# A change to a kernel

A Trainium2 kernel in raw Bass. Each change is traced through the code before it is run; then its result is given, and at the end why.

## The inputs

From the reference program:

~~~python
D_MODEL = 1024
BATCH = 1
SEQ = 512
DEPTH = 2
CHUNK = 64
N_MIXERS = 4
RMS_EPS = 1e-6
A_HEADS = 16
A_HEAD_DIM = D_MODEL // A_HEADS
A_WIDTH = A_HEADS * A_HEAD_DIM
A_LEFT_CHUNKS = 8
A_BAND = (A_LEFT_CHUNKS + 1) * CHUNK
A_MAX_REL = 256
A_REL_SIZE = (CHUNK - 1) + A_MAX_REL + 1
SG_FF = 6 * D_MODEL
SG_HALF = SG_FF // 2
SG_GROUPS = 8
SG_WINDOW = 128
GLA_HEADS = 4
GLA_KEY_WIDTH = D_MODEL // 2
GLA_VALUE_WIDTH = D_MODEL
GLA_DK = GLA_KEY_WIDTH // GLA_HEADS
GLA_DV = GLA_VALUE_WIDTH // GLA_HEADS
GLA_GATE_RANK = 16
GLA_TAU = 16.0
GLA_IN_WIDTH = 2 * GLA_KEY_WIDTH + 2 * GLA_VALUE_WIDTH + GLA_GATE_RANK
SB_HEADS = 16
SB_HEAD_DIM = D_MODEL // SB_HEADS
SB_WIDTH = SB_HEADS * SB_HEAD_DIM
SB_BLOCK = 128
FFN_HIDDEN = 4 * D_MODEL
DEPTH_2 = 1
ATTN_WIDTH = 512
N_HEADS = 8
HEAD_DIM = 64
N_KV_GROUPS = 2
HEADS_PER_GROUP = N_HEADS // N_KV_GROUPS
KV_WIDTH = N_KV_GROUPS * HEAD_DIM
CMP_LEN = 32
CMP_STRIDE = 16
CMP_HIDDEN = 256
SEL_BLOCK = 64
SEL_TOPN = 16
def setup_inputs(seed=0):
    out = dict(first_inputs(seed))
    for name, value in second_inputs(seed + 1).items():
        if name != "x":
            out[name + "_2"] = value
    return out
def setup_inputs(seed=0):
    import zlib
    import numpy as np
    out = dict(_drawn_inputs(seed))
    spreads = {}
    factors = {'norm_mix': 3.529,
     'a_q_gain': 8.0,
     'a_k_gain': 8.0,
     'a_rel_bias': 3.118,
     'b_v_gain': 6.637,
     'b_b_s': 5.618,
     'b_ada_2': 8.0,
     'norm_g_2': 8.0,
     'q_norm_g_2': 8.0,
     'k_cmp_norm_g_2': 21.679,
     'k_slc_norm_g_2': 8.0,
     'k_win_norm_g_2': 8.0,
     'cmp_pos_k_2': 8.0,
     'cmp_pos_v_2': 8.0,
     'cmp_w1_k_2': 6.278,
     'cmp_w2_k_2': 6.613,
     'ssm_a_re_2': 64.0,
     'ssm_a_im_2': 64.0,
     'ssm_log_dt_2': 64.0,
     'ssm_b_re_2': 64.0,
     'ssm_b_im_2': 64.0,
     'ssm_c_re_2': 64.0,
     'ssm_c_im_2': 64.0,
     'glu_w_2': 3.521,
     'glu_b_2': 200.0}
    for name, (base, spread) in spreads.items():
        noise = np.random.default_rng([zlib.crc32(name.encode()), seed]).standard_normal(out[name].shape)
        drawn = base * np.exp(spread * noise) if base else spread * noise
        out[name] = __import__('jax').numpy.asarray(drawn.astype(out[name].dtype))
    for name, factor in factors.items():
        out[name] = (out[name] * factor).astype(out[name].dtype)
    return out
~~~

## The kernel

This version passes the check below. Parts that the changes do not touch are left out, as marked.

~~~python
import concourse.bass as bass
from concourse import mybir
from concourse.alu_op_type import AluOpType as ALU
from contextlib import ExitStack
import math
F32 = mybir.dt.float32
F32R = mybir.dt.float32r
ACT = mybir.ActivationFunctionType
AX = mybir.AxisListType
P = 128
T = 512
D = 1024
KT = D // P
TT = T // P
HT = T // 2
SLAB = 2048
# ... lines 17 to 36 left out
S_HZ = S_HCV + 3
S_HGLU = S_HZ + 3
S_HOUT = S_HGLU + 1
N_SLABS = S_HOUT + 4
H_SLABS = 0, 1, 2, 3, 4, 13, 6, 7, 14, 9, 10, 5, 8, 11, 12, (16, 0), (18, 0), 15, (16, 1), (18, 1)
# ... lines 42 to 48 stand in the diff
A_HEADS, HD = 16, 64
A_EARLY = 3
SG_HALF, SG_GROUPS = 3072, 8
H_HEADS, H_GROUPS, N_BR = 8, 2, 3
CMP_N, CMP_PAD = 31, 32
# ... lines 54 to 62 left out
def program(nc, I, out, tab_d, tz_d):
    ctx = ExitStack()
    with ctx:
        sems = {}
        def sem(name):
            if name not in sems:
                sems[name] = ctx.enter_context(nc.semaphore(name))
            return sems[name]
        def sb(name, shape, dt=F32):
            return ctx.enter_context(nc.sbuf_tensor(name, shape, dt))
        ARENA = nc.sbuf_base + 31 & ~31
        placed = [0]
        def at(name, offset, shape, dt=F32):
            size = 4 * math.prod(shape[1:])
            assert ARENA + offset + size <= nc.sbuf_usable_end, (name, offset, size)
            return nc.alloc_sbuf_tensor_at(name, shape, dt, offset=ARENA + offset)
# ... lines 79 to 82 left out
        K = 1024
        placed[0] = 109 * K
        xT = seq("xT", [P, KT, T])
        h_hi = seq("h_hi", [P, KT, T], F32R)
        h_lo = seq("h_lo", [P, KT, T], F32R)
        assert placed[0] == 157 * K
        w_raw = seq("w_raw", [P, 2, SLAB])
        w_hi = seq("w_hi", [P, SLAB], F32R), seq("w_hi1", [P, SLAB], F32R)
        w_lo = seq("w_lo", [P, SLAB], F32R), seq("w_lo1", [P, SLAB], F32R)
        mod = seq("mod", [P, N_ADA])
        mod_b = seq("mod_b", [P, N_ADA])
        mod_s = seq("mod_s", [P, 16])
        norm_g = seq("norm_g", [P, 5, KT])
        mod_a = seq("mod_a", [P, KT])
        ident = seq("ident", [P, P])
        ones = seq("ones", [P, P])
        eps = seq("eps", [P, 1])
        rstd = seq("rstd", [P, 32])
        stat = seq("stat", [P, 32])
        aqk_g = seq("aqk_g", [P, 2])
        bv_g = seq("bv_g", [P, SG_HALF // P])
        neg_max = seq("neg_max", [P, 8])
        row_sum = seq("row_sum", [P, 8])
        row_inv = seq("row_inv", [P, 8])
# ... lines 107 to 118 stand in the diff
        relu2 = at("relu2", 36 * K, [P, 2, T])
        a_qT = at("a_qT", 0, [P, A_HEADS // 2, T])
        a_kT = at("a_kT", 16 * K, [P, A_HEADS // 2, T])
        a_v = at("a_v", 32 * K, [P, TT, D])
        a_qn = at("a_qn", 48 * K, [P, 2, TT, 512])
# ... lines 124 to 236 left out
        ps = [ctx.enter_context(nc.psum_tensor(f"ps{b}", [P, 512], F32)) for b in range(8)]
# ... lines 238 to 244 left out
            def add(self, name, n=1):
                self.at[name] = self.at.get(name, 0) + n
                return self(name)
            def base(self, name):
                return self.at.get(name, 0)
# ... lines 250 to 258 left out
        def ps_of(c):
            return ps[c.base("bank") % 8]
        def wait(eng, name, value):
            if not isinstance(value, int) or value > 0:
                eng.wait_ge(sem(name), value)
        A_WALK = [("p", 0), ("p", 1), ("x", 0), ("p", 2), ("x", 1), ("p", 3), ("x", 2), ("v", 0), ("x", 3)]
        UNITS_A = [(h + par, it) for h in range(0, A_HEADS, 2) for it in range(TT) for par in range(2)]
        UNITS_H = [(i, it, br, g) for i in range(4) for it in range(TT) for br in (1, 2) for g in range(H_GROUPS)]
# ... lines 267 to 279 left out
        U_STEPS = {step: (n // 3, n % 3) for n, step in enumerate((15, 16, 17, 19, 20, 21, 24, 25, 26, 28, 29, 30))}
        CMP_STEPS = {step: (n // 3, n % 3) for n, step in enumerate((6, 9, 13, 23, 27, 31, 35, 38, 41, 46, 50, 57))}
        CMP_ADD = {16 * i + 22: i for i in range(4)}
        ZA_STEP = SIDE_H.starts[1] + 2
        H_USES = sorted([*SIDE_H.starts, KCT_STEP, *U_STEPS, *CMP_STEPS])
        H_READ = len(SIDE_A.starts) + 1 + H_USES.index(SIDE_H.starts[-1]) + 1
        ZA_READ = len(SIDE_A.starts) + 1 + H_USES.index(SIDE_H.starts[1]) + 1
# ... lines 287 to 302 stand in the diff
                    sp.dma_start(w_raw[:, s, :], I["slabs"][i * 2 + s]).then_inc(sem(f"raw_in{s}"), 16)
            for n, slab in enumerate(H_SLABS):
                sp.wait_ge(sem("lo_done"), S_HQ + n - 1)
                if isinstance(slab, int):
                    sp.dma_start(w_raw[:, n % 2, :], I["slabs"][S_HQ + slab]).then_inc(sem(f"raw_in{n % 2}"), 16)
                else:
                    first, half = slab
                    sp.dma_start(w_raw[:, n % 2, :].rearrange("p (s c) -> p s c", s=2),
                                 I["slabs"][S_HQ + first:S_HQ + first + 2, :, D * half:D * half + D].rearrange("s p c -> p s c"))\
                      .then_inc(sem(f"raw_in{n % 2}"), 16)
            for m in range(KT):
                sp.wait_ge(sem("x_final"), m + 1)
                sp.dma_start(out[:, m, :], xT[:, m, :]).then_inc(sem("stored"), 16)
# ... lines 316 to 323 stand in the diff
                for k in range(k0, k1):
# ... lines 325 to 332 stand in the diff
                        gp.wait_ge(sem("s_done"), 2 * TT * (h // 2 - 1))
                    gp.dma_start(a_bias[:, h % 4, :], I["a_bias"][h]).then_inc(sem(f"bias_in{h % 4}"), 16)
                if h >= 2:
                    ada(16 + ADA_QKV + h - 2, 16 + ADA_QKV + h - 1)
            def s5_tables(layer):
                first = 48 if layer == 0 else 2 * ADA_TILES
# ... lines 339 to 341 left out
                for b in range(2):
                    blk, k = 2 * layer + b, first + 2 * b * per
                    if blk % 2:
                        gp.wait_ge(sem("tab_done"), blk)
                    gp.dma_start(s5_in[:], I["s5_in"][blk]).then_inc(sem("s5_in"), 16)
                    gp.dma_start(dsk[:], I["dsk"][blk]).then_inc(sem("s5_in"), 16)
                    ada(k + (2 if b else 0), k + per + early + 2)
                    gp.wait_ge(sem("ktp_done"), blk + 1)
# ... lines 350 to 353 left out
                    gp.wait_ge(sem("tab_done"), blk + 1)
                    gp.dma_start(tab_d[blk], s5_tab[:]).then_inc(sem("s5_stored"), 16)
                    ada(k + per + middle + 2, k + 2 * per + (0 if b else 2))
            gp.wait_ge(sem("slab_used"), S_FFN0)
            s5_tables(0)
            gp.wait_ge(sem("slab_used"), S_BV)
            gp.wait_ge(sem("s5_stored"), 16 * (L + 1) * 2)
            gp.dma_start(b_ws[:], I["b_ws"]).then_inc(sem("bws_in"), 16)
            gp.dma_start(b_bs[:], I["b_bs"][0:1].to_broadcast([P, SG_GROUPS, P])).then_inc(sem("bws_in"), 16)
            ada(64, 2 * ADA_TILES)
            gp.wait_ge(sem("slab_used"), S_FFN1)
            s5_tables(1)
            gp.wait_ge(sem("ada_used"), N_ADA)
# ... lines 367 to 381 left out
        def _(pe):
            c = Count()
            mm = nc.tensor.matmul
            def bank(full=False):
                wait(pe, "acc_free", c("bank", -7))
                b = ps_of(c)
                c.add("bank")
                return b
            def three(o, w, x, start, stop, weights_move=False):
                for n, (a, b) in enumerate(((0, 0), (0, 1), (1, 0))):
                    l, r = (x[a], w[b]) if weights_move else (w[a], x[b])
                    last = mm(o, l, r, start=start and n == 0, stop=stop and n == 2)
                return last
            def slab_t(x, nk=KT, tiles=2, ready=None, first=True, final=True, after=None, banks=None, n=T):
                s = c.base("slab") % 2
                wait(pe, "lo_done", c("slab", 1))
                for m in range(tiles):
                    b = banks[m] if banks else bank()
                    for k in range(nk):
                        if ready and m == 0:
                            pe.wait_ge(sem(ready[0]), c(ready[1], k + 1))
                        cols = slice((k * tiles + m) * P, (k * tiles + m + 1) * P)
                        last = three(b[:, 0:n], (w_hi[s][:, cols], w_lo[s][:, cols]), (x[0](k), x[1](k)),
                                     first and k == 0, final and k == nk - 1)
                    last.then_inc(sem("slab_used" if m == tiles - 1 else "acc_full"), 1)
# ... lines 407 to 414 left out
            def panel_natural():
                bs = [bank() for _ in range(TT)]
                for half in range(2):
                    s = c.base("slab") % 2
                    wait(pe, "lo_done", c("slab", 1))
                    for t in range(TT):
                        ts = slice(t * P, (t + 1) * P)
                        for kk in range(4):
                            k, cols = 4 * half + kk, slice(kk * 512, (kk + 1) * 512)
# ... lines 424 to 426 left out
                            last.then_inc(sem("slab_used"), 1)
                        elif half:
                            last.then_inc(sem("acc_full"), 1)
                    c.add("slab")
            norm_banks = {}
            def reserve(half):
                norm_banks[half] = c.base("bank") + 1, bank(), bank()
            def sums(half):
# ... lines 435 to 438 left out
                for t in range(2):
                    ts = slice(HT * half + t * P, HT * half + (t + 1) * P)
                    mm(b[:, t:t + 1], acc[:, ts], ones[:, 0:1], start=True, stop=False)
                    last = mm(b[:, t:t + 1], sq7[:, ts], ones[:, 0:1], start=False, stop=True)
                last.then_inc(sem("nsum"), 1)
            def spread(half):
                n, _, b = norm_banks[half]
                pe.wait_ge(sem("acc_free"), n)
                for t in range(2):
                    j = 2 * half + t
                    last = mm(b[:, t * P:(t + 1) * P], rstd[:, j:j + 1].to_broadcast([P, P]), ident[:], start=True, stop=True)
                last.then_inc(sem("nbc"), 1)
                c.add("halves")
# ... lines 452 to 457 left out
            def half_tiles(x, half, ready, beside):
                for j in range(2):
                    s = (c.base("slab") + j) % 2
                    wait(pe, "lo_done", c("slab", 1 + j))
                    for m in range(2):
                        b = bank()
                        for k in range(KT):
                            ready(k)
                            cols, ts = slice((k * 2 + m) * P, (k * 2 + m + 1) * P), slice(HT * half, HT * half + HT)
# ... lines 467 to 469 left out
                        last.then_inc(sem("slab_used" if half and m else "acc_full"), 1)
                if half:
                    c.add("slab", 2)
            def tail(x, ready=None):
# ... lines 474 to 476 left out
                def beside(j, m, k):
                    if (j, m, k) == (0, 0, 7):
                        sums(0)
                    if (j, m, k) == (0, 1, 5):
                        spread(0)
                half_tiles(x, 0, lambda k: None, lambda j, m, k: None)
                reserve(0)
                half_tiles(x, 1, lambda k: None, beside)
            def head():
                def beside(j, m, k):
                    if (j, m, k) == (0, 0, KT - 1):
                        sums(1)
                    if (j, m, k) == (0, 1, 5):
                        spread(1)
                reserve(1)
# ... lines 492 to 500 stand in the diff
                        s = (c.base("slab") + j) % 2
                        wait(pe, "lo_done", c("slab", 1 + j))
                        for t in range(2):
                            ts = slice(HT * half + t * P, HT * half + (t + 1) * P)
                            for kk in range(4):
                                k, cols = 4 * j + kk, slice(kk * 512, (kk + 1) * 512)
                                h_ready(half, k)
                                last = three(bs[t][:], (w_hi[s][:, cols], w_lo[s][:, cols]), (h_hi[:, k, ts], h_lo[:, k, ts]),
                                             k == 0, k == KT - 1, weights_move=True)
                            if half and t:
                                last.then_inc(sem("slab_used"), 1)
# ... lines 512 to 518 stand in the diff
                c.add("slab", 2)
                c.add("norms")
            def transposes(src, signal, parts=P):
                b, col = bank(), 0
                for a in src:
                    w = a.shape[0]
                    last = nc.tensor.transpose(b[0:a.shape[-1], col:col + w], a, ident[0:w, 0:w])
# ... lines 526 to 554 left out
                                pe.wait_ge(sem("xo_lo"), i - 1)
# ... lines 556 to 559 left out
                        last.then_inc(sem("o_full"), 1)
# ... lines 561 to 574 left out
                last.then_inc(sem("slab_used" if u % plan.uses == plan.uses - 1 else "acc_full"), 1)
# ... lines 576 to 592 left out
            def ffn():
                hid = tile_of(hid_hi, hid_lo)
                for q in range(QUARTERS):
# ... lines 596 to 600 left out
                        slab_t(H)
                    if q == QUARTERS - 1:
                        tail(hid, ready=("hid_lo_done", "hid"))
                        s5_stage(15)
                    else:
# ... lines 606 to 625 stand in the diff
                    pe.wait_ge(sem("qn_done"), TT * (p + 1))
                    for b in range(4):
                        transposes([a_qn[:, p % 2, t, b * P:(b + 1) * P] for t in range(TT)], "xp_full")
            pe.wait_ge(sem("acc_free"), c("bank"))
            def score_a(u):
                h, it = u
                r = slice(HD * (h % 2), HD * (h % 2) + HD)
# ... lines 633 to 637 left out
            def pair_a(u, k, sl):
                t, cols = u % TT, slice(k * 256, (k + 1) * 256)
                return (ps[7][:, 0:256], (w_hi[sl][:, cols], w_lo[sl][:, cols]),
# ... lines 641 to 684 left out
            for kind in range(2):
                pe.wait_ge(sem("bl_done"), kind + 1)
                b = bank()
                for half in range(2):
                    s = c.base("slab") % 2
                    wait(pe, "lo_done", c("slab", 1))
                    for k in range(KT):
                        cols, j = slice(k * 256, (k + 1) * 256), 8 * half + k
                        last = three(b[0:2 * CMP_PAD, 0:256], (w_hi[s][:, cols], w_lo[s][:, cols]), (bl_hi[:, j, :], bl_lo[:, j, :]),
                                     j == 0, j == 15, weights_move=True)
                    last.then_inc(sem("slab_used"), 1)
# ... lines 696 to 702 left out
            pe.wait_ge(sem("acc_free"), c("bank"))
# ... lines 704 to 813 left out
                last.then_inc(sem("slab_used" if o % 4 == 3 else "acc_full"), 1)
# ... lines 815 to 843 left out
                last.then_inc(sem("slab_used" if m == 3 else "acc_full"), 1)
# ... lines 845 to 858 left out
                          .then_inc(sem("slab_used" if (pair, j) == (1, 1) else "acc_full"), 1)
                c.add("slab")
        @block.scalar
        def _(act):
            c = Count()
            A = nc.scalar.activation
            def split():
                n = c.base("split")
                if c.reg is None and n >= N_SLABS:
                    return
                s = n % 2
                act.wait_ge(sem(f"raw_in{s}"), (c("split", -s) if c.reg is None else c("split", -s)) * 8 + 16)
                wait(act, "slab_used", c("split", -1))
                A(w_hi[s][:], w_raw[:, s, :], ACT.Copy).then_inc(sem("hi_done"), 1)
                c.add("split")
            def full(m, tiles=2):
                if m == tiles - 1:
                    act.wait_ge(sem("slab_used"), c("slab", 1))
                else:
                    act.wait_ge(sem("acc_full"), c.add("full"))
# ... lines 879 to 884 left out
                c.add("bank", tiles)
                c.add("slab")
            def natural(use, begun=False):
                if not begun:
                    split()
                c.add("slab")
                natural_end(use)
# ... lines 892 to 896 left out
            def head_natural(use):
                head()
                c.add("slab")
                for t in range(2):
                    use(t, full(t, TT))
                split()
                for t in range(2, TT):
                    use(t, full(t, TT))
                c.add("slab")
            def square(o, half):
                act.wait_ge(sem("acc_free"), c("bank"))
                i = o if half is None else o + 3 * half
                ts = slice(0, T) if half is None else slice(HT * half, HT * half + HT)
# ... lines 910 to 913 left out
                else:
                    wait(act, "nacc", 9 * (c.base("tails") - 1) + i - 2)
                    to = sq_x[:, i % 2, 0:T if half is None else HT]
                A(to, xT[:, o, ts], ACT.Square).then_inc(sem("nsq"), 1)
            def tail():
# ... lines 919 to 927 left out
                for o in range(4, KT):
                    c.add("bank")
                    c.add("full")
                    if o == KT - 1:
                        A(stat[:, 8:9], eps[:], ACT.Sqrt)
                    square(o, 0)
                root(0)
                high_norm(0, split)
                for o in range(4, KT):
                    c.add("bank")
                    c.add("slab" if o % 2 else "full")
# ... lines 939 to 960 stand in the diff
                split()
                root(1)
                high_norm(1)
            def side(plan, s, place):
                if plan.slab(s):
                    split()
                u = plan.copy(s)
                if u is not None:
                    if u % plan.uses == plan.uses - 1:
                        c.add("slab")
                        act.wait_ge(sem("slab_used"), c("slab"))
                    else:
                        act.wait_ge(sem("acc_full"), c.add("full"))
                    o = place(u)
                    A(o, ps[7][:, 0:o.shape[-1]], ACT.Copy).then_inc(sem("side_free"), 1)
            def u_copy(b, part):
                act.wait_ge(sem("u_full"), 3 * b + part + 1)
                if part < 2:
                    o = U[:, :, 64 * part:64 * part + 64].rearrange("n g (j c) -> n j g c", c=CH)
                    A(o, ps[7][0:NCH, :].rearrange("n (j g c) -> n j g c", j=4, g=8), ACT.Copy).then_inc(sem("side_free"), 1)
                else:
                    A(UT[:, GB * b:GB * b + GB, :], ps[7][:].rearrange("p (g n) -> p g n", n=NCH), ACT.Copy).then_inc(sem("side_free"), 1)
            def attention_a(place):
                for s in range(8 * (KT - 1) + 14):
# ... lines 985 to 990 left out
                            act.wait_ge(sem("o_full"), u // 2 - 1)
                        A(a_pt[:, u % 4, 0:n], ps[3 + u % 2][:, 0:n], ACT.Copy).then_inc(sem("pt_ready"), 1)
                    if s < NUA:
# ... lines 994 to 997 left out
                        A(a_p[:, s % 6, 0:n], a_p[:, s % 6, 0:n], ACT.Exp, bias=neg_max[:, s % 8:s % 8 + 1], scale=-1.0,
                          accum_out=row_sum[:, s % 8:s % 8 + 1]).then_inc(sem("e_done"), 1)
# ... lines 1000 to 1002 left out
                        A(h_hi[:, i, :], a_oT[:, i, :], ACT.Copy).then_inc(sem("xo_hi"), 1)
                    i = (s - 13) // 8
                    if s % 8 == 5 and i >= A_EARLY:
                        act.wait_ge(sem("o_full"), 4 * i + 4)
                        A(h_hi[:, i, :], ps[5 + i % 2][:], ACT.Copy).then_inc(sem("xo_hi"), 1)
# ... lines 1008 to 1031 left out
            def ffn():
                for q in range(QUARTERS):
                    if q == 0:
                        head()
                        for g in range(8):
# ... lines 1037 to 1042 left out
                            A(relu[:, g % 2, 0:HT], b[:, 0:HT], ACT.Relu).then_inc(sem("relu_done"), 1)
# ... lines 1044 to 1066 left out
                            skip_t()
            def high_half(g, behind):
                ts = slice(HT * (g // 4), HT * (g // 4) + HT)
                act.wait_ge(sem("acc_free"), c("bank", -behind))
                A(hid_hi[:, g % 4, ts], relu2[:, g % 2, 0:HT], ACT.Copy).then_inc(sem("hid_hi_done"), 1)
# ... lines 1072 to 1094 stand in the diff
                        wait(act, "a_red", p)
                        act.wait_ge(sem("acc_free"), c("bank"))
                        A(a_sq[:, t, :], a_qn[:, p % 2, t, :], ACT.Square).then_inc(sem("a_sq_done"), 1)
                    natural(square_a, p == 0)
                    act.wait_ge(sem("a_red"), p + 1)
                    A(rstd[:], stat[:], ACT.Sqrt, bias=eps[:], scale=1.0 / HD).then_inc(sem("a_std"), 1)
                elif kind == "v":
                    natural(None)
# ... lines 1103 to 1112 left out
            A(stat[:, 0:TT], stat[:, 0:TT], ACT.Sqrt, bias=eps[:], scale=1.0 / SG_HALF).then_inc(sem("v_std"), 1)
            for ch in range(CHUNKS):
                for s in range(4):
                    split()
                    for m in range(2):
                        b = full(m)
                        wait(act, "acc_free", c("bank", -1))
                        A(b_u[:], b[:], ACT.Gelu).then_inc(sem("bu_done"), 1)
                        c.add("bank")
                        act.wait_ge(sem("acc_free"), c("bank"))
# ... lines 1123 to 1163 left out
            for s in range(NUH + 3):
# ... lines 1165 to 1186 left out
                if s < NUH:
# ... lines 1188 to 1191 left out
                    A(h_p[:, s % 5, 0:n], h_p[:, s % 5, 0:n], ACT.Exp, bias=neg_max[:, s % 8:s % 8 + 1], scale=-1.0,
                      accum_out=row_sum[:, s % 8:s % 8 + 1]).then_inc(sem("hp_ready"), 1)
# ... lines 1194 to 1224 left out
                    act.wait_ge(sem("acc_free"), c("bank", -2))
# ... lines 1226 to 1231 left out
        def _(dve):
            c = Count()
            V = nc.vector
            tt, ts_, stt, cp = V.tensor_tensor, V.tensor_scalar, V.scalar_tensor_tensor, V.tensor_copy
            def step(ins, *more):
                for i in (ins, *more):
                    i.then_inc(sem("dve_step"), 1)
                    c.add("step")
                dve.wait_ge(sem("dve_step"), c("step"))
            def split():
                n = c.base("split")
                if c.reg is None and n >= N_SLABS:
                    return
                s = n % 2
                dve.wait_ge(sem("hi_done"), c("split", 1))
                tt(w_lo[s][:], w_raw[:, s, :], w_hi[s][:].bitcast(F32), ALU.subtract).then_inc(sem("lo_done"), 1)
                c.add("split")
            def full(m, tiles=2):
                if m == tiles - 1:
                    dve.wait_ge(sem("slab_used"), c("slab", 1))
                else:
                    dve.wait_ge(sem("acc_full"), c.add("full"))
                b = ps_of(c)
                c.add("bank")
                return b
            def free(ins, n=1):
                ins.then_inc(sem("acc_free"), n)
            def freed():
                dve.wait_ge(sem("acc_free"), c("bank"))
# ... lines 1261 to 1272 stand in the diff
            ada_base = [0]
            def ada_put():
                n, first = c.base("ada") - ada_base[0], c("ada", ada_base[0] - c.base("ada"))
                dve.wait_ge(sem("ada_used"), c("ada"))
                tt(mod[:, bass.ds(first, n)], mod_s[:, 0:n], mod_b[:, bass.ds(first, n)], ALU.add).then_inc(sem("mod_done"), 1)
                c.add("mod")
                dve.wait_ge(sem("mod_done"), c("mod"))
                ada_base[0] = c.base("ada")
# ... lines 1281 to 1289 left out
            def add_square(o, half=None):
                n, i = c.base("tails") - 1, o + 3 * (half or 0)
                ts = slice(0, T) if half is None else slice(HT * half, HT * half + HT)
                dve.wait_ge(sem("nsq"), 12 * n + 1 + o + 4 * (half or 0))
                wait(dve, "nacc", 9 * n + i - 1)
                tt(acc[:, ts], acc[:, ts], sq_x[:, i % 2, 0:T if half is None else HT], ALU.add).then_inc(sem("nacc"), 1)
            def residual_half(g, o, half):
                b = full(o % 2 if half else 0)
                ts = slice(HT * half, HT * half + HT)
# ... lines 1299 to 1301 left out
            def tail(g, extra=lambda s: None):
# ... lines 1303 to 1315 left out
                for o in range(4, KT):
                    residual_half(g, o, 0)
                    add_square(o - 1, 0 if o > 4 else None)
                    if o == 5:
                        scales()
                invert(0)
                apply(0, split)
                for o in range(4, KT):
                    residual_half(g, o, 1)
                    if o > 4:
                        add_square(o - 1, 1)
            SHIFT = 0, 24, 48, 72, 96
            def scales():
                i = c.base("tails")
# ... lines 1330 to 1348 stand in the diff
                            free(ins)
# ... lines 1350 to 1356 stand in the diff
            def head():
                split()
                invert(1)
                apply(1)
            def natural(use, tiles=0, begun=False):
                if not begun:
                    split()
                c.add("slab")
                ada(tiles, 0)
                natural_end(use)
# ... lines 1367 to 1371 left out
            def head_natural(use):
                head()
                c.add("slab")
                for t in range(2):
                    use(t, full(t, TT))
                split()
                for t in range(2, TT):
                    use(t, full(t, TT))
                c.add("slab")
            def ffn(g, layer):
                per, slots = ADA_FFN[layer]
                for q in range(QUARTERS):
                    def beside(s):
# ... lines 1385 to 1538 left out
            def s5_stage(s):
# ... lines 1540 to 1554 left out
                elif s == 7:
                    h_cos()
                elif s == 8:
                    chunk_angles(32)
                elif s == 9:
# ... lines 1560 to 1582 stand in the diff
                    step(V.reciprocal(stat[:], rstd[:]))
                    for t in range(TT):
                        q = a_qn[:, p % 2, t, :].rearrange("p (h d) -> p h d", d=HD)
                        tt(q, q, stat[:, 8 * t:8 * t + 8].unsqueeze(2).to_broadcast([P, 8, HD]), ALU.mult).then_inc(sem("qn_done"), 1)
                elif kind == "v":
                    natural(lambda t, b: free(cp(a_v[:, t, p * 512:(p + 1) * 512], b[:])), 4)
                else:
                    for i in range(4):
                        dve.wait_ge(sem("xp_full"), 4 * p + i + 1)
                        o = (a_qT if p < 2 else a_kT)[:, 4 * (p % 2) + i, :]
                        free(ts_(o, ps_of(c)[:], aqk_g[:, p // 2:p // 2 + 1], HD ** -0.5 if p < 2 else 1.0, ALU.mult, ALU.mult))
                        c.add("bank")
            ada_put()
# ... lines 1596 to 1618 left out
                    dve.wait_ge(sem("xo_hi"), i + 1)
                    tt(h_lo[:, i, :], a_oT[:, i, :], h_hi[:, i, :].bitcast(F32), ALU.subtract).then_inc(sem("xo_lo"), 1)
# ... lines 1621 to 1623 left out
                        dve.wait_ge(sem("o_full"), 4 * i + 4)
                        cp(a_oT[:, i, :], ps[5 + i % 2][:]).then_inc(sem("o_kept"), 1)
                    else:
                        dve.wait_ge(sem("xo_hi"), i + 1)
                        tt(h_lo[:, i, :], ps[5 + i % 2][:], h_hi[:, i, :].bitcast(F32), ALU.subtract).then_inc(sem("xo_lo"), 1)
# ... lines 1629 to 1637 left out
            for p in range(6):
# ... lines 1639 to 1641 left out
                def sq(t, b):
                    dve.wait_ge(sem("bv_done"), TT * p + t + 1)
                    v = b_v[:, t, p * 512:(p + 1) * 512]
                    free(V.tensor_tensor_reduce(out=b[:], in0=v, in1=v, scale=1.0, scalar=0.0, op0=ALU.mult, op1=ALU.add,
                                                accum_out=vss[:, t, p:p + 1]))
# ... lines 1647 to 1783 left out
                dve.wait_ge(sem("slab_used"), c("slab", 1))
# ... lines 1785 to 1968 left out
    def natural(w):
        K, N = w.shape
        return w.reshape(K // 512, 4, 128, N // 512, 512).transpose(3, 0, 2, 1, 4).reshape(-1, 128, SLAB)
    def transposed(w):
        K, N = w.shape
# ... lines 1974 to 1984 left out
    cols = np.cumsum([0, 512] + [128] * 6 + [512, 24, 512, 512])
# ... lines 1986 to 1992 left out
    slabs = np.concatenate([natural(a_in[:, :2560]), transposed(a_in[:, 2560:]), transposed(a["a_w_out"][0])] + ffn(0)
                           + [natural(b_in[:, SG_HALF:])] + b_slabs + ffn(1)
                           + [natural(heads(q, 64)), natural(np.concatenate([ksl, kwn, vsl, vwn], 1)),
                              transposed(np.concatenate([kcr, vcr], 1)), za[:1]] + down(a["cmp_w1_k_2"][0], 2) + [za[1:]]
                           + down(a["cmp_w1_v_2"][0], 2) + [transposed(z_s), transposed(u), glu, transposed(w_out)])
    assert slabs.shape == (N_SLABS, 128, SLAB), slabs.shape
    col = lambda v: v.reshape(-1, 128).T
    ada = lambda m: m.T.reshape(-1, 128, D)
    A = {"slabs": slabs, "ada": np.concatenate([ada(a["ada_w"][0]), ada(a["ada_w"][1]), ada(a["w_ada_2"][0])]),
         "xT": a["x"][0].T.reshape(KT, 128, T).transpose(1, 0, 2), "ident": np.eye(128),
         "norm_g": np.stack([col(a["norm_mix"][0]), col(a["norm_ffn"][0]), col(a["norm_mix"][1]), col(a["norm_ffn"][1]),
                             col(a["norm_g_2"][0])], 1),
         "mod_b": np.concatenate([col(a["ada_b"][0]), col(a["ada_b"][1]), col(a["b_ada_2"][0])], 1),
         "aqk_g": np.stack([np.tile(a["a_q_gain"][0], 2), np.tile(a["a_k_gain"][0], 2)], 1),
         "bv_g": col(a["b_v_gain"][0]), "c": np.concatenate([a["c"], a["c_2"]])}
    p, y = np.arange(128)[:, None], np.arange(T)[None, :]
    bias = a["a_rel_bias"][0][:, np.clip(p - y + 384, -63, 256) + 63]
# ... lines 2010 to 2031 left out
    half = np.repeat([-1.0, 1.0], 64)
# ... lines 2033 to 2044 left out
    arrays, I = {}, {}
# ... lines 2046 to 2048 left out
        I[name] = nc.dram_tensor(f"in_{name}", v.shape, F32, kind="ExternalInput").ap()
# ... lines 2050 to 2056 left out
~~~

## The check

Each version is built for the chip and then run in the instruction-level simulator with its race detector on. The run must end, and the outputs must be finite and agree with the reference within bounds. A version can fail by a data race, a semaphore race, a deadlock, NaN or inf, wrong values, a read of memory that it has not written, or a refusal by the build. The simulator fills memory that was never written with NaN and refuses most reads of bytes that still belong to an earlier tile.

## Change 1, to the kernel above

~~~diff
--- before.py
+++ after.py
@@ -42,7 +42,7 @@
 ADA_TILES = 48
 ADA2_TILES = 24
 N_ADA = 2 * ADA_TILES + ADA2_TILES
-ADA_FIRST = 12
+ADA_FIRST = 16
 ADA_QKV = 16
 ADA_FFN = (4, (0, 2, 4, 5)), (6, (0, 1, 2, 3, 4, 5))
 ADA_BV = 0, 4, 4, 5, 4, 4
@@ -107,12 +107,13 @@
         vss = seq("vss", [P, TT, 6])
         ada_raw = at("ada_raw", 93 * K, [P, 2, D])
         cond = at("cond", 101 * K, [P, 2, D])
-        ada_first = at("ada_first", 44 * K, [P, ADA_FIRST, D])
+        ada_first = [at(f"ada_first{k}", (44 + 8 * k if k < 6 else 8 * (k - 6)) * K, [P, 2, D]) for k in range(KT)]
+        pre0 = at("pre0", 16 * K, [P, KT // 2, T])
         sq7 = at("sq7", 36 * K, [P, T])
         acc = at("acc", 38 * K, [P, T])
         sq_x = at("sq_x", 40 * K, [P, 2, T])
-        PRE_AT = 16 * K, 48 * K, 70 * K, 101 * K, 70 * K
-        pre = [at(f"pre{n}", o, [P, KT // 2, HT]) for n, o in enumerate(PRE_AT)]
+        PRE_AT = 48 * K, 70 * K, 101 * K, 70 * K
+        pre = [at(f"pre{n + 1}", o, [P, KT // 2, HT]) for n, o in enumerate(PRE_AT)]
         hid_hi = at("hid_hi", 0, [P, KT, T], F32R)
         hid_lo = at("hid_lo", 16 * K, [P, KT, T], F32R)
         relu = at("relu", 32 * K, [P, 2, T])
@@ -287,16 +288,15 @@
         SIDE_ALL = len(SIDE_A.starts) + 1 + len(H_USES)
         @block.sync
         def _(sp):
-            q = ADA_FIRST // 4
-            for i in range(4):
-                sp.dma_start(ada_first[:, q * i:q * (i + 1), :], I["ada"][q * i:q * (i + 1)].rearrange("k p d -> p k d"))\
-                  .then_inc(sem(f"first_in{i}"), 16)
-                if i == 1:
-                    for name, tile in (("xT", xT), ("ident", ident), ("norm_g", norm_g), ("mod_b", mod_b), ("aqk_g", aqk_g),
-                                       ("bv_g", bv_g)):
-                        sp.dma_start(tile[:], I[name]).then_inc(sem("consts_in"), 16)
-            for s in range(2):
-                sp.dma_start(w_raw[:, s, :], I["slabs"][s]).then_inc(sem(f"raw_in{s}"), 16)
+            for i in range(KT // 2):
+                sp.dma_start(xT[:, 2 * i:2 * i + 2, :], I["xT"][:, 2 * i:2 * i + 2, :]).then_inc(sem(f"x_in{i}"), 16)
+            for name, tile in (("ident", ident), ("norm_g", norm_g), ("mod_b", mod_b), ("aqk_g", aqk_g), ("bv_g", bv_g)):
+                sp.dma_start(tile[:], I[name]).then_inc(sem("consts_in"), 16)
+            for k in range(KT):
+                for part in range(2):
+                    sp.dma_start(ada_first[k][:, part, :], I["ada"][KT * part + k]).then_inc(sem(f"pair_in{k}"), 16)
+                if k in (1, 3):
+                    sp.dma_start(w_raw[:, k // 2, :], I["slabs"][k // 2]).then_inc(sem(f"raw_in{k // 2}"), 16)
             with sp.Fori(1, S_HQ // 2) as i:
                 for s in range(2):
                     sp.wait_ge(sem("lo_done"), i * 2 + (s - 1))
@@ -316,8 +316,7 @@
             sp.wait_ge(sem("stored"), 16 * KT)
         @block.gpsimd
         def _(gp):
-            for s in range(2):
-                gp.dma_start(cond[:, s, :], I["c"][s:s + 1, :].to_broadcast([P, D])).then_inc(sem("c_in"), 16)
+            gp.dma_start(cond[:, 0, :], I["c"][0:1, :].to_broadcast([P, D])).then_inc(sem("c_in0"), 16)
             gp.memset(ones[:], 1.0).then_inc(sem("ones_set"), 1)
             gp.memset(eps[:], EPS).then_inc(sem("ones_set"), 1)
             def ada(k0, k1):
@@ -325,8 +324,10 @@
                     if k >= ADA_FIRST + 2:
                         gp.wait_ge(sem("ada_used"), k - 1)
                     gp.dma_start(ada_raw[:, k % 2, :], I["ada"][k]).then_inc(sem(f"ada_in{k % 2}"), 16)
+            gp.wait_ge(sem("pair_in7"), 32)
+            gp.dma_start(cond[:, 1, :], I["c"][1:2, :].to_broadcast([P, D])).then_inc(sem("c_in1"), 16)
             ada(ADA_FIRST, 16 + ADA_QKV)
-            gp.wait_ge(sem("acc_free"), 4 + 4 * len(A_WALK))
+            gp.wait_ge(sem("acc_free"), 2 + 4 * len(A_WALK))
             for h in range(A_HEADS + 2):
                 if h < A_HEADS:
                     if h >= 4:
@@ -492,9 +493,8 @@
                 half_tiles(H, 0, lambda k: h_ready(0, k), beside)
                 half_tiles(H, 1, lambda k: h_ready(1, k), lambda j, m, k: None)
                 c.add("norms")
-            def head_natural(beside=True):
-                if beside:
-                    reserve(1)
+            def head_natural():
+                reserve(1)
                 for half in range(2):
                     bs = [bank(), bank()]
                     for j in range(2):
@@ -512,7 +512,7 @@
                             elif j:
                                 last.then_inc(sem("acc_full"), 1)
                             if half == 0 and j == 0:
-                                if t == 0 and beside:
+                                if t == 0:
                                     sums(1)
                                 if t == 1:
                                     spread(1)
@@ -606,20 +606,40 @@
                         for s in range(4):
                             s5_stage(8 * (q % 2) + 4 + s)
                             slab_t(hid, ready=("hid_lo_done", "hid") if s == 0 else None)
-            pe.wait_ge(sem("consts_in"), 96)
+            def first_norm():
+                b_sum, b = bank(), bank()
+                for k in range(KT):
+                    pe.wait_ge(sem("nsq0"), k + 1)
+                    for t in range(TT):
+                        last = mm(b_sum[:, t:t + 1], sq_x[:, k % 2, t * P:(t + 1) * P], ones[:, 0:1],
+                                  start=k == 0 and t == 0, stop=k == KT - 1, skip_group_check=True)
+                    last.then_inc(sem("nsum0"), 1)
+                pe.wait_ge(sem("acc_free"), 1)
+                for t in range(TT):
+                    last = mm(b[:, t * P:(t + 1) * P], rstd[:, t:t + 1].to_broadcast([P, P]), ident[:], start=True, stop=True)
+                last.then_inc(sem("nbc0"), 1)
+            def first_panel():
+                bs = [bank() for _ in range(TT)]
+                for k in range(KT):
+                    s = k // 4
+                    if k % 4 == 0:
+                        wait(pe, "lo_done", s + 1)
+                    pe.wait_ge(sem("nlo0"), k + 1)
+                    for t in range(TT):
+                        ts, cols = slice(t * P, (t + 1) * P), slice(k % 4 * 512, (k % 4 + 1) * 512)
+                        last = three(bs[t][:], (w_hi[s][:, cols], w_lo[s][:, cols]), (h_hi[:, k, ts], h_lo[:, k, ts]),
+                                     k == 0, k == KT - 1, weights_move=True)
+                        if k == KT - 1 and t < TT - 1:
+                            last.then_inc(sem("acc_full"), 1)
+                    if k % 4 == 3:
+                        last.then_inc(sem("slab_used"), 1)
+                c.add("slab", 2)
+            pe.wait_ge(sem("consts_in"), 80)
             pe.wait_ge(sem("ones_set"), 2)
-            sum0 = bank(), bank()
-            norm_banks[0], norm_banks[1] = (1, sum0[0], bank()), (2, sum0[1], bank())
-            for k in range(KT):
-                pe.wait_ge(sem("nsq0"), k + 1)
-                for t in range(TT):
-                    last = mm(norm_banks[t // 2][1][:, t % 2:t % 2 + 1], sq_x[:, k % 2, t * P:(t + 1) * P], ones[:, 0:1],
-                              start=k == 0 and t % 2 == 0, stop=k == KT - 1, skip_group_check=True)
-                last.then_inc(sem("nsum0"), 1)
-            spread(0)
+            first_norm()
             for kind, p in A_WALK:
                 if kind == "p" and p == 0:
-                    head_natural(False)
+                    first_panel()
                 elif kind != "x":
                     panel_natural()
                 else:
@@ -939,22 +959,19 @@
                     square(o, 1)
             def root(half):
                 b = ps_of(c)
-                c.add("bank", 2 if c.base("tails") else 1)
-                if c.base("tails"):
-                    act.wait_ge(sem("nsum"), 2 * c.base("tails") - 1 + half)
-                else:
-                    act.wait_ge(sem("nsum0"), KT)
+                c.add("bank", 2)
+                act.wait_ge(sem("nsum"), 2 * c.base("tails") - 1 + half)
                 A(stat[:, 2 * half:2 * half + 2], b[:, 0:2], ACT.Sqrt, bias=eps[:], scale=1.0 / D).then_inc(sem("nstd"), 1)
             SHIFT = 0, 24, 48, 72, 96
             def high_norm(half, work=None):
                 i = c.base("tails")
-                n, ts = 2 * i + half, slice(HT * half, HT * half + HT)
+                n, ts = 2 * (i - 1) + half, slice(HT * half, HT * half + HT)
                 for k in range(KT):
                     if k < KT - 1:
                         act.wait_ge(sem("npre"), (KT - 1) * n + k + 1)
                     else:
                         act.wait_ge(sem("acc_free"), c("bank"))
-                    A(h_hi[:, k, ts], pre[i][:, k % 4, :], ACT.Identity, bias=mod[:, SHIFT[i] + k:SHIFT[i] + k + 1]).then_inc(sem("nhi"), 1)
+                    A(h_hi[:, k, ts], pre[i - 1][:, k % 4, :], ACT.Identity, bias=mod[:, SHIFT[i] + k:SHIFT[i] + k + 1]).then_inc(sem("nhi"), 1)
                     if work and k == 3:
                         work()
             def head():
@@ -1072,23 +1089,30 @@
             def high(g, behind):
                 act.wait_ge(sem("acc_free"), c("bank", -behind))
                 A(hid_hi[:, g, :], relu2[:, g % 2, :], ACT.Copy).then_inc(sem("hid_hi_done"), 1)
-            act.wait_ge(sem("c_in"), 32)
-            for s in range(2):
-                A(cond[:, s, :], cond[:, s, :], ACT.Silu).then_inc(sem("cond_done"), 1)
-            act.wait_ge(sem("consts_in"), 96)
+            def silu(which):
+                act.wait_ge(sem(f"c_in{which}"), 16)
+                A(cond[:, which, :], cond[:, which, :], ACT.Silu).then_inc(sem("cond_done"), 1)
+            def first_high(k):
+                act.wait_ge(sem("npre0"), k + 1)
+                A(h_hi[:, k, :], pre0[:, k % 4, :], ACT.Identity, bias=mod[:, k:k + 1]).then_inc(sem("nhi0"), 1)
+            silu(0)
+            act.wait_ge(sem("consts_in"), 80)
             act.wait_ge(sem("ones_set"), 2)
+            A(stat[:, 8:9], eps[:], ACT.Sqrt)
             for k in range(KT):
+                act.wait_ge(sem(f"x_in{k // 2}"), 16)
                 if k >= 2:
                     act.wait_ge(sem("nsum0"), k - 1)
                 A(sq_x[:, k % 2, :], xT[:, k, :], ACT.Square).then_inc(sem("nsq0"), 1)
+            act.wait_ge(sem("nsum0"), KT)
+            A(stat[:, 0:TT], ps_of(c)[:, 0:TT], ACT.Sqrt, bias=eps[:], scale=1.0 / D).then_inc(sem("nstd0"), 1)
+            c.add("bank", 2)
             split()
-            split()
-            root(0)
-            root(1)
-            c.add("bank")
-            high_norm(0)
-            c.add("bank")
-            high_norm(1)
+            for k in range(KT):
+                first_high(k)
+                if k == 1:
+                    split()
+            silu(1)
             for kind, p in A_WALK:
                 if kind == "p":
                     def square_a(t, b):
@@ -1261,12 +1285,8 @@
             def ada(n, which):
                 for _ in range(n):
                     o, s = c.base("ada") - ada_base[0], c.base("ada") % 2
-                    first = c.reg is None and c.base("ada") < ADA_FIRST
-                    if first:
-                        dve.wait_ge(sem(f"first_in{c.base('ada') * 4 // ADA_FIRST}"), 16)
-                    else:
-                        dve.wait_ge(sem(f"ada_in{s}"), c("ada", -s - ADA_FIRST) * 8 + 16)
-                    w = ada_first[:, c.base("ada"), :] if first else ada_raw[:, s, :]
+                    dve.wait_ge(sem(f"ada_in{s}"), c("ada", -s - ADA_FIRST) * 8 + 16)
+                    w = ada_raw[:, s, :]
                     V.tensor_tensor_reduce(out=w, in0=w, in1=cond[:, which, :], scale=1.0, scalar=0.0, op0=ALU.mult, op1=ALU.add,
                                            accum_out=mod_s[:, o:o + 1]).then_inc(sem("ada_used"), 1)
                     c.add("ada")
@@ -1330,19 +1350,19 @@
                 step(stt(mod_a[:], mod[:, SHIFT[i] + 8:SHIFT[i] + 16], 1.0, norm_g[:, i, :], ALU.add, ALU.mult))
             def invert(half):
                 r = slice(2 * half, 2 * half + 2)
-                dve.wait_ge(sem("nstd"), 2 * c.base("tails") + half + 1)
+                dve.wait_ge(sem("nstd"), 2 * c.base("tails") + half - 1)
                 free(V.reciprocal(rstd[:, r], stat[:, r]))
                 c.add("bank")
             def apply(half, work=None):
                 i = c.base("tails")
-                n, ts, sh = 2 * i + half, slice(HT * half, HT * half + HT), SHIFT[i]
+                n, ts, sh = 2 * (i - 1) + half, slice(HT * half, HT * half + HT), SHIFT[i]
                 dve.wait_ge(sem("nbc"), n + 1)
                 b = ps_of(c)
                 c.add("bank")
                 for k in range(KT + 2):
                     if k < KT:
                         wait(dve, "nlo", KT * n + k - 3)
-                        ins = stt(pre[i][:, k % 4, :], xT[:, k, ts], mod_a[:, k:k + 1], b[:, 0:HT], ALU.mult, ALU.mult)
+                        ins = stt(pre[i - 1][:, k % 4, :], xT[:, k, ts], mod_a[:, k:k + 1], b[:, 0:HT], ALU.mult, ALU.mult)
                         if k < KT - 1:
                             ins.then_inc(sem("npre"), 1)
                         else:
@@ -1350,7 +1370,7 @@
                     if k >= 2:
                         o = k - 2
                         dve.wait_ge(sem("nhi"), KT * n + o + 1)
-                        stt(h_lo[:, o, ts], pre[i][:, o % 4, :], mod[:, sh + o:sh + o + 1], h_hi[:, o, ts].bitcast(F32), ALU.add, ALU.subtract)\
+                        stt(h_lo[:, o, ts], pre[i - 1][:, o % 4, :], mod[:, sh + o:sh + o + 1], h_hi[:, o, ts].bitcast(F32), ALU.add, ALU.subtract)\
                             .then_inc(sem("nlo"), 1)
                     if work and k == 5:
                         work()
@@ -1560,23 +1580,70 @@
                     k_rows()
                 elif s == 10:
                     h_sin()
+            def first_pair(k):
+                dve.wait_ge(sem(f"pair_in{k}"), 32)
+                for part in range(2):
+                    w, o = ada_first[k][:, part, :], KT * part + k
+                    V.tensor_tensor_reduce(out=w, in0=w, in1=cond[:, 0, :], scale=1.0, scalar=0.0, op0=ALU.mult, op1=ALU.add,
+                                           accum_out=mod_s[:, o:o + 1]).then_inc(sem("ada_used"), 1)
+                c.add("ada", 2)
+            def first_scales(k0, k1):
+                two = lambda a: a[:, 0:16].rearrange("p (a k) -> p a k", k=KT)[:, :, k0:k1]
+                dve.wait_ge(sem("ada_used"), c("ada"))
+                step(tt(two(mod), two(mod_s), two(mod_b), ALU.add))
+                step(stt(mod_a[:, k0:k1], mod[:, KT + k0:KT + k1], 1.0, norm_g[:, 0, k0:k1], ALU.add, ALU.mult))
+            def first_pre(k):
+                if k >= 4:
+                    dve.wait_ge(sem("nlo0"), k - 3)
+                stt(pre0[:, k % 4, :], xT[:, k, :], mod_a[:, k:k + 1], ps[1][:], ALU.mult, ALU.mult).then_inc(sem("npre0"), 1)
+            def first_low(k):
+                dve.wait_ge(sem("nhi0"), k + 1)
+                stt(h_lo[:, k, :], pre0[:, k % 4, :], mod[:, k:k + 1], h_hi[:, k, :].bitcast(F32), ALU.add, ALU.subtract)\
+                    .then_inc(sem("nlo0"), 1)
+            dve.wait_ge(sem("consts_in"), 80)
+            dve.wait_ge(sem("ones_set"), 2)
+            for i in range(KT // 2):
+                dve.wait_ge(sem(f"x_in{i}"), 16)
+            dve.wait_ge(sem("nstd0"), 1)
+            free(V.reciprocal(rstd[:, 0:TT], stat[:, 0:TT]))
+            dve.wait_ge(sem("cond_done"), 1)
+            first_pair(0)
+            first_pair(1)
+            first_scales(0, 2)
+            dve.wait_ge(sem("nbc0"), 1)
+            first_pre(0)
+            first_pre(1)
+            split()
+            first_low(0)
+            first_low(1)
+            first_pair(2)
+            first_pair(3)
+            first_scales(2, 4)
+            for k in (2, 3):
+                first_pre(k)
+            for k in (2, 3):
+                first_low(k)
+            split()
+            first_pair(4)
+            first_pair(5)
+            first_scales(4, 6)
+            for k in (4, 5):
+                first_pre(k)
+            for k in (4, 5):
+                first_low(k)
+            for k in (6, 7):
+                first_pair(k)
+                first_scales(k, k + 1)
+                first_pre(k)
+                first_low(k)
+            dve.wait_ge(sem("nlo0"), KT)
+            free(V.engine_nop())
+            c.add("bank", 2)
+            ada_base[0] = c.base("ada")
             dve.wait_ge(sem("cond_done"), 2)
-            ada(14, 0)
-            dve.wait_ge(sem("consts_in"), 96)
-            dve.wait_ge(sem("ones_set"), 2)
-            split()
-            ada(1, 0)
-            split()
-            ada(1, 0)
-            ada_put()
-            scales()
-            invert(0)
-            invert(1)
-            apply(0)
-            apply(1)
             for kind, p in A_WALK:
                 if kind == "p":
-                    natural(lambda t, b: free(cp(a_qn[:, p % 2, t, :], b[:])), 3, p == 0)
+                    natural(lambda t, b: free(cp(a_qn[:, p % 2, t, :], b[:])), 4 if p else 0, p == 0)
                     dve.wait_ge(sem("a_sq_done"), TT * (p + 1))
                     V.tensor_reduce(stat[:], a_sq[:].rearrange("p t (h d) -> p (t h) d", d=HD), AX.X, ALU.add).then_inc(sem("a_red"), 1)
                     dve.wait_ge(sem("a_std"), p + 1)
~~~

### Trace

1. Hunks in order.
- `ADA_FIRST` 12 to 16: the `ada_raw` slots and the `ada_in` arithmetic.
- `ada_first` becomes eight [P,2,D] tiles at 44 to 92K and 0 to 16K. `pre0` is added at 16K, and the `pre` list loses its first entry.
- sync: four `x_in` loads, five constant loads, `pair_in0..7`, and slabs 0 and 1 after pairs 1 and 3.
- gpsimd: `c_in0`, then `c_in1` behind `pair_in7`; the `acc_free` offset goes from 4 to 2.
- PE: `head_natural` loses its flag; `first_norm` (two banks) and `first_panel` (four banks) are new.
- ACT: `root` and `high_norm` are rebased; `silu`, `first_high` and four-column root added.
- DVE: `ada`, `invert` and `apply` are rebased. The pair/scale/pre/low sequence and an `engine_nop` are new. Ada tiles per panel are now 0, 4, 4, 4.

2. Memory. One pair is 2*1024*4 = 8192 bytes, so k=0 is 44-52K, k=5 is 84-92K, k=6 is 0-8K and k=7 is 8-16K. `pre0` is 4*512*4 = 8192 bytes, 16-24K. `sq_x` is 40-44K, `ada_raw` starts at 93K, and `cond` covers 101-109K. None of the concurrently live startup buffers printed here overlap. Do later tiles land on unread bytes? `a_qn` (48-64K) and `a_qT` (0-16K) are written by DVE after the last `first_scales`, which waits `ada_used` at 16. `a_kT` covers `pre0`, but is written after `nlo0` reached 8. ACT writes `a_sq` only after `acc_free` reaches its bank count, beyond all of this. The offset of `a_sq` is left out, but that order covers any of these ranges.

3. Loads. Each `pair_in{k}` gets two DMAs and is waited at 32, the full count. `o = KT * part + k` matches `I["ada"][KT * part + k]`, so pair 3 fills columns 3 and 11. `consts_in` gets 5*16 = 80, and all printed waits say 80. ACT waits `x_in{k // 2}` at 16 before each pair of squares; DVE waits all four before reading `xT`. PE does not read `xT` in the new code. `raw_in0` and `raw_in1` reach 16 each. The sync loop at i=1 waits `lo_done` 1 and 2 before it reloads the two slots.

4. Sums. Banks 0 and 1 are `b_sum` and `b`. Only k=0,t=0 has `start`. The Trainium skill's PSUM page says that clears the bits of the whole bank over the written quadrants. Columns 1 to 3 then overwrite at k=0, and every column adds for k=1..7. Squares 0 and 1 fill both `sq_x` slots; square 2 waits `nsum0` 1, square 7 waits 6. ACT reads bank 0 after `nsum0` is 8, when no more matmuls target it. Its `eps` operand is covered by `ones_set` 2.

5. Broadcast. `nstd0` 1 lets DVE invert four columns and raise `acc_free` to 1; PE waits for that 1 before reading `rstd`. Four `start=True` matmuls write disjoint 128-column pieces. Each later clear touches bits only and no piece accumulates again, so data survives. DVE waits `nbc0` before reading `ps[1]`.

6. Could the scale steps be read too early? `first_scales(0, 2)` waits `ada_used` 4, adds columns 0,1,8,9 under `step`, then forms `mod_a[:, 0:2]` from `mod[:, 8:10]` under another `step`. Views are [P,2,2], and [P,2,1] for k=6 and 7. ACT reads `mod[:, k:k+1]` only after `npre0` k+1, issued after those steps. Later pairs end at `ada_used` 8, 12, 14 and 16, agreeing with `c.add("ada", 2)`.

7. `pre0` ring. `first_pre(0)` and `first_pre(1)` fill slots 0 and 1; `first_high` reads them; `first_low(k)` waits `nhi0` k+1, which also implies that DVE's own write completed. k=4 waits `nlo0` 1, and k=7 waits 4, so each old slot has had both readers finish. Both low halves and the high halves are in place when PE waits `nlo0` k+1.

8. Is there a cycle at the splits? ACT does split 0, high 0, high 1, split 1, high 2 onward. DVE does pre 0, pre 1, split 0, low 0, low 1, pairs 2 and 3, pre 2, pre 3, low 2, low 3, split 1. ACT's split 0 needs only `raw_in0`, and split 1 needs `raw_in1`; neither waits on `slab_used`. DVE's two splits wait `hi_done` 1 and 2, both produced without a later DVE action. High 2 and 3 need only `npre0` 3 and 4, ahead of DVE's low 2. PE's k=0 and k=4 need `lo_done` 1 and 2. Nothing in this DVE sequence waits on `first_panel`. No cycle.

9. Panel counts. `first_panel` holds banks 2-5. k=3 and k=7 raise `slab_used` to 2; t=0,1,2 at k=7 raise `acc_full` to 3. `full(t, TT)` expects three `acc_full` and then `slab_used` at the second slab. ACT and DVE both add two banks beforehand, hence start at `ps[2]`.

10. Bank reuse. Panel 1 takes banks 6, 7, 8, 9. Bank 8 is `ps[0]` and waits `acc_free` 1, after ACT's read. Bank 9 is `ps[1]` and waits 2. The increment to 2 is on `V.engine_nop()` behind `nlo0` 8, so all eight `ps[1]` reads are complete. The Trainium skill's VectorE page says an ENGINE_NOP does reach the engine; the builder method is not printed elsewhere. The gpsimd wait becomes 2 + 4*9 = 38, equal to two startup frees and 36 walk frees.

11. Ada ring. gpsimd loads tiles 16 and 17 free, then tile 18 after `ada_used` 17. DVE's tile 16 waits `ada_in0` at 16, tile 17 waits `ada_in1` at 16, tile 18 waits 32. The walk consumes 0+4+4+4 for p and 4 for v, 16 in all, ending at 32 = 16+`ADA_QKV`. `ada_base[0]` is 16, so `ada_put` writes `mod[:, 16:32]`. The load of `cond[:, 1, :]` waits on `pair_in7`, which has no dependence on gpsimd; `silu(1)` follows and DVE waits `cond_done` 2.

12. Later norms. The old startup gave two `nstd`, two `nbc`, 14 `npre`, 16 `nhi` and 16 `nlo`; all now have separate `0` names or vanish. At tails=1, half 0, `invert` waits 1 and `apply` has n=0, waiting `nbc` 1 and `nhi` 1. `high_norm` waits `npre` 1. `pre[i - 1]` for i=1..4 gives 48, 70, 101, 70K, as before. On PE, `first_panel` omits `c.add("norms")`, fitting a zero base. `spread` also counted `halves` twice at startup and no longer does; no printed line reads `halves`, and the body of `h_ready` and part of that of `sums` are left out, so this offset cannot be checked.

13. Weighing. No printed line gives a race, a cycle or a wrong index. The riskiest new access is PE's reuse of `ps[1]` after eight DVE reads, closed by `dve.wait_ge(sem("nlo0"), KT)` before the freeing `engine_nop`. Residual risk lies in the unseen `halves` counter and in unseen waits with startup offsets. The forecast is that the version passes.

Verdict before the run: it passes the check (chance of passing: 82 in 100).

### Result

The version failed with a data race.

~~~text
PsumBankConflict: PSUM bank conflict (core 0): Activation READ(ps6) and the earlier PE WRITE(ps6) both use PSUM bank 6, partitions 0-31, and nothing orders them: the earlier instruction is PE instruction #1157 and engine Activation is only synchronized with PE instructions through #1156.
Prior Instruction I-2086 :  PE Matmult wait:S[xo_lo]>=1 out=[dt.float32@ps6_set:[[512, 128], [1, 512]]] in=[dt.float32r@h_hi_50_set:[[4096, 128], [1, 512]], dt.float32r@w_hi_53_set:[[2048, 128], [1, 128]]] start_tensor_calc=True stop_tensor_calc=False tile_size=(128, 128) tile_position=(0, 0) 
Current Instruction I-11084 : ACT Activation wait:S[o_full]>=32 out=[dt.float32r@h_hi_50_set+3584:[[4096, 128], [1, 512]]] in=[dt.float32@ps6_set:[[512, 128], [1, 512]], 0, 1, 0] func=ActivationFunctionType.Copy  update:S[xo_hi]++1
~~~

## Trying a fix

The message pairs ACT's Copy of `ps[5 + i % 2]` at `o_full` 32, hence i=7 and bank 6, with PE's matmul behind `xo_lo` 1 into ps6. That matmul starts on `h_hi[:, 0, :]`, likely the output projection taking rotating banks while the last head outputs remain unread. Attention uses fixed banks and adds none to the printed count. Before the change the count after the walk was 4 + 4*9 = 40, so the next bank was `ps[0]`. The two-bank `first_norm` makes it 38, hence `ps[6]`. The `acc_free` waits cover rotating users, not fixed ones. The repair can restore the old phase: count two unused banks in PE, ACT and DVE, free them, and mend gpsimd's total. Padding at startup also restores every later bank number.

~~~diff
--- before.py
+++ after.py
@@ -328,5 +328,5 @@
             gp.dma_start(cond[:, 1, :], I["c"][1:2, :].to_broadcast([P, D])).then_inc(sem("c_in1"), 16)
             ada(ADA_FIRST, 16 + ADA_QKV)
-            gp.wait_ge(sem("acc_free"), 2 + 4 * len(A_WALK))
+            gp.wait_ge(sem("acc_free"), 4 + 4 * len(A_WALK))
             for h in range(A_HEADS + 2):
                 if h < A_HEADS:
@@ -619,4 +619,5 @@
                     last = mm(b[:, t * P:(t + 1) * P], rstd[:, t:t + 1].to_broadcast([P, P]), ident[:], start=True, stop=True)
                 last.then_inc(sem("nbc0"), 1)
+                c.add("bank", 2)
             def first_panel():
                 bs = [bank() for _ in range(TT)]
@@ -1107,5 +1108,5 @@
             act.wait_ge(sem("nsum0"), KT)
             A(stat[:, 0:TT], ps_of(c)[:, 0:TT], ACT.Sqrt, bias=eps[:], scale=1.0 / D).then_inc(sem("nstd0"), 1)
-            c.add("bank", 2)
+            c.add("bank", 4)
             split()
             for k in range(KT):
@@ -1638,6 +1639,6 @@
                 first_low(k)
             dve.wait_ge(sem("nlo0"), KT)
-            free(V.engine_nop())
-            c.add("bank", 2)
+            free(V.engine_nop(), 3)
+            c.add("bank", 4)
             ada_base[0] = c.base("ada")
             dve.wait_ge(sem("cond_done"), 2)
~~~

`first_panel` now takes banks 4 to 7 and the next panel banks 8 to 11, waiting for 1 to 4 frees. The reciprocal gives one and the `engine_nop` three, after all reads of `ps[1]`. The walk ends at 40 on every engine, so the projection starts at `ps[0]` again. An increment of three is a small risk. The larger one is the left-out reading of `norms` in `h_ready`, which this race may have hidden. Chance of passing: 85 in 100.

The patched version passed the check.

The run confirms that the padded count removes the conflict, and it shows no fault from `halves` or `norms`; the patched version was not run on a chip. It cures the fault. Panel 1 still waits for the `engine_nop`, which now gives three frees, so no overlap there is given up. That attention "adds none" to the count, and that the matmul is the projection's, are guesses at left-out lines. The padding could also stand after the walk. No hunk was tested alone.

## Why change 1 failed

The rule that decides is the kernel's own: the counter is also an address, `return ps[c.base("bank") % 8]`, while `wait(pe, "acc_free", c("bank", -7))` orders only counted users. With the shorter startup that wait asks for 31 frees, passed before attention began. Before the change, 40 % 8 = 0 kept the first rotating bank away from the last output banks. The PSUM page of the Trainium skill makes overlapping access to one bank and quadrant an error. A chip would be harmed (not run).

The trace in hindsight. Step 10 stopped too early, though what it states holds. It computed "2 + 4*9 = 38, equal to two startup frees and 36 walk frees" and closed on the agreement of increments and wait. It stopped the bank trace at panel 1, although the same number selects the bank.

The printed attention code names `ps[3 + u % 2]`, `ps[5 + i % 2]` and `ps[7]` directly, and the printed `bank()` wait covers only counted frees. Carrying 38 past attention would have raised the question of the last output bank.

Step 13 therefore named the wrong riskiest access: the reuse of `ps[1]` was indeed ordered, and the danger lay after attention. Its "No printed line gives a race" trusted the totals. The counts of steps 9 and 11 hold on recount.

To carry over. When a change alters how many entries a rotating PSUM counter takes, carry the count modulo the number of banks to the next section that names banks directly and compare the banks on entering and on leaving it, because matching wait totals do not preserve the phase.
